# A change to a kernel

A Trainium2 kernel in raw Bass. Each change is traced through the code before it is run; then its result is given, and at the end why.

## The inputs

From the reference program:

~~~python
D_MODEL = 1024
BATCH = 1
SEQ = 512
DEPTH = 1
CHUNK = 64
QBLK = 128
ATT_HEADS = 16
ATT_HEAD_DIM = 64
ATT_WIDTH = ATT_HEADS * ATT_HEAD_DIM
POOL_WINDOWS = (2, 4, 8, 16)
POOL_GROUPS = len(POOL_WINDOWS)
POOL_WIDTH = D_MODEL
POOL_GROUP_DIM = POOL_WIDTH // POOL_GROUPS
SSM_EXPAND = 2
SSM_INNER = SSM_EXPAND * D_MODEL
SSM_HEAD_DIM = 64
SSM_HEADS = SSM_INNER // SSM_HEAD_DIM
SSM_GROUPS = 4
SSM_HEADS_PER_GROUP = SSM_HEADS // SSM_GROUPS
SSM_STATE = 128
SSM_CONV = 4
SSM_CONV_DIM = SSM_INNER + 2 * SSM_GROUPS * SSM_STATE
N_BRANCHES = 3
N_EXPERTS = 16
N_EXPERT_GROUPS = 4
EXPERTS_PER_GROUP = N_EXPERTS // N_EXPERT_GROUPS
TOP_K = 2
EXPERT_DFF = 512
MOE_BLOCK = 256
DEEPNORM_ALPHA = (2 * DEPTH) ** 0.25
DEEPNORM_BETA = (8 * DEPTH) ** -0.25
LN_EPS = 1e-5
RMS_EPS = 1e-6
IN_SPLITS = (ATT_WIDTH, ATT_WIDTH, ATT_WIDTH, ATT_HEADS, POOL_WIDTH,
             SSM_INNER, SSM_CONV_DIM, SSM_HEADS, N_BRANCHES * D_MODEL)
IN_WIDTH = sum(IN_SPLITS)
DEPTH_2 = 2
def setup_inputs(seed=0):
    out = dict(first_inputs(seed))
    for name, value in second_inputs(seed + 1).items():
        if name != "x":
            out[name + "_2"] = value
    return out
def setup_inputs(seed=0):
    import zlib
    import numpy as np
    out = dict(_drawn_inputs(seed))
    spreads = {}
    factors = {'b_forget': 44.68,
     'pool_scale': 3.384,
     'conv_b': 8.0,
     'd_skip': 6.687,
     'ssm_norm_w': 3.836,
     'b_ada': 2.943,
     'ln_ffn_b': 2.697,
     'mla_q_norm_2': 8.0,
     'mla_kv_norm_2': 8.0,
     'ssm_log_dt_2': 61.976,
     'ssm_a_re_2': 64.0,
     'ssm_a_im_2': 55.736,
     'ssm_b_re_2': 64.0,
     'ssm_b_im_2': 64.0,
     'ssm_c_re_2': 64.0,
     'ssm_c_im_2': 64.0,
     'ssm_b_glu_2': 64.0,
     'mlp_b1_2': 8.0,
     'mlp_b2_2': 6.092,
     'mod_mix_b_2': 8.0,
     'mod_ffn_b_2': 5.072,
     'ln_mix_b_2': 3.735,
     'ln_ffn_b_2': 3.889}
    for name, (base, spread) in spreads.items():
        noise = np.random.default_rng([zlib.crc32(name.encode()), seed]).standard_normal(out[name].shape)
        drawn = base * np.exp(spread * noise) if base else spread * noise
        out[name] = __import__('jax').numpy.asarray(drawn.astype(out[name].dtype))
    for name, factor in factors.items():
        out[name] = (out[name] * factor).astype(out[name].dtype)
    return out
~~~

## The kernel

This version passes the check below. Parts that the changes do not touch are left out, as marked.

~~~python
from contextlib import ExitStack, contextmanager
import math
import concourse.bass as bass
from concourse import mybir
F32 = mybir.dt.float32
I32 = mybir.dt.int32
F32R = mybir.dt.float32r
ALU = mybir.AluOpType
ACT = mybir.ActivationFunctionType
AX = mybir.AxisListType
P = 128
D = 1024
# ... lines 13 to 15 left out
STRIP = 512
FT = STRIP // P
HALF = STRIP // 2
HT = HALF // P
HEADS, HD = 16, 64
G_SSM, R_SSM, P_SSM, N_SSM = 4, 8, 64, 128
SSM_INNER = G_SSM * R_SSM * P_SSM
KG = SSM_INNER // G_SSM // P
KI = SSM_INNER // P
CONV = 4
XBC_TILES = (SSM_INNER + 2 * G_SSM * N_SSM) // P
Q0, K0, V0 = 0, D, 2 * D
F0 = 3 * D
U0 = F0 + HEADS
Z0 = U0 + D
XBC0 = Z0 + SSM_INNER
B0 = XBC0 + SSM_INNER
C0 = B0 + G_SSM * N_SSM
DT0 = XBC0 + XBC_TILES * P
GATE0 = DT0 + G_SSM * R_SSM
IN_WIDTH = GATE0 + 3 * D
POOL_WINDOWS = (2, 4, 8, 16)
PAD = max(POOL_WINDOWS)
NE, EG, DFF = 16, 4, 512
KE = DFF // P
TOP = 2
NBLK = NE + (TOP * T - NE) // P
ALPHA_1 = 2 ** 0.25
LN_EPS, RMS_EPS = 1e-5, 1e-6
MLA_HEADS, NOPE, ROPE, VD = 8, 128, 64, 128
QL, KVL = 256, 128
GC, STATE = 16, 64
S5_GROUPS = D // GC
S5_TILES = S5_GROUPS * STATE // P
DF2 = 4 * D
K2 = DF2 // P
ALPHA_2 = 4 ** 0.25
NEG = -1e30
TWO_PI = 2 * math.pi
PI_SAFE = 3.1415925
PI_A = 6.28125
PI_B = 0.0019350051879882812
PI_C = TWO_PI - PI_A - PI_B
ROUND = 12582912.0
VECTORS = [
    ("c", 8), ("b_ada", 48), ("pool_scale", 8), ("conv_b", 24), ("ssm_norm_w", 16), ("ln_mix_g", 8), ("ln_mix_b", 8),
    ("conv_w", 96), ("ln_ffn_g", 8), ("ln_ffn_b", 8), ("c_2", 8), ("mla_kv_norm_2", 1), ("mla_q_norm_2", 2),
    ("mod_mix_b_2", 48), ("mod_ffn_b_2", 48), ("ssm_a_re_2", 32),
    ("mlp_b1_2", 64), ("mlp_b2_2", 16), ("ssm_a_im_2", 32), ("ssm_d_2", 8), ("ssm_b_glu_2", 8),
    ("ln_mix_g_2", 16), ("ln_mix_b_2", 16), ("ln_ffn_g_2", 16), ("ln_ffn_b_2", 16),
]
def vector_places():
    at, places = 0, {}
    for name, rows in VECTORS:
        if at % P + rows > P:
            at += P - at % P
        places[name] = (at, rows)
        at += rows
    return places, (at + P - 1) // P
class Steps:
    def __init__(self, eng, sem, base=0):
        self.eng, self.sem, self.base, self.n = eng, sem, base, 0
    def __call__(self, ins):
        ins.then_inc(self.sem, 1)
        self.n += 1
        self.eng.wait_ge(self.sem, self.base + self.n)
    def start(self, ins):
        ins.then_inc(self.sem, 1)
        self.n += 1
        return self.n
    def after(self, n):
        self.eng.wait_ge(self.sem, self.base + n)
class Kernel:
    def __init__(self, nc, stack, ins):
        self.nc, self.stack, self.ins = nc, stack, ins
        self.finished = []
        self.ps = stack.enter_context(nc.psum_tensor("banks", [P, 8, 512], F32))
    def sb(self, name, shape, dt=F32, stack=None):
        return (stack or self.stack).enter_context(self.nc.sbuf_tensor(name, shape, dt))
    @contextmanager
    def stage(self, name, *sems, primed=()):
        with ExitStack() as stack:
            s = {x: stack.enter_context(self.nc.semaphore(f"{name}_{x}")) for x in sems}
            self.primed = [s[x] for x in primed]
            with self.nc.Block() as block:
                yield block, s, lambda n, shape, dt=F32: self.sb(f"{name}_{n}", shape, dt, stack)
            self.finished = list(s.values())
    def clear(self, sp):
        for x in self.finished:
            sp.sem_clear(x)
        for x in self.primed:
            sp.sem_inc(x, 1)
def constants_stage(k):
    nc, ps = k.nc, k.ps
    places, groups = vector_places()
    k.places = places
    k.ident = k.sb("ident", [P, P])
    k.ones = k.sb("ones", [P, P])
    k.future_mask = k.sb("future_mask", [P, P])
    k.past_cap = k.sb("past_cap", [P, P])
    k.cols = k.sb("cols", [P, groups * P])
    k.eps_ln = k.sb("eps_ln", [P, 1])
    k.eps_rms = k.sb("eps_rms", [P, 1])
    k.silu_c = k.sb("silu_c", [P, 2, KD])
    k.mod = k.sb("mod", [P, 48 + 4 * 24])
    k.x = k.sb("x", [P, KD, T])
    k.neg_f = k.sb("neg_f", [HEADS, T])
    rows_of = {"conv_w": "k (j p) -> (k j) p", "ssm_a_re_2": "(j two) s -> j (two s)", "ssm_a_im_2": "(j two) s -> j (two s)"}
    with k.stage("constants", "rows_zeroed", "rows_loaded", "x_loaded", "pool_step", "consts_ready", "params_turned",
                 "params_copied", "x_turned", "x_copied", "sig_done", "vec_step") as (block, s, sb):
        rows = sb("rows", [P, groups, P])
        xt = sb("xt", [P, TB, D])
        sig = sb("sig", [P, 2, KD])
        @block.sync
        def _(sp):
            k.clear(sp)
            sp.dma_start(xt[:], k.ins["x"][0].rearrange("(b p) d -> p b d", p=P)).then_inc(s["x_loaded"], 16)
            sp.wait_ge(s["rows_zeroed"], 1)
            for name, (at, n) in places.items():
                a = k.ins[name]
                if name in ("conv_w", "ssm_a_re_2", "ssm_a_im_2"):
                    a = a[0].rearrange(rows_of[name], p=P) if name == "conv_w" else a[0].rearrange(rows_of[name], two=2)
                else:
                    a = a.rearrange("l (j p) -> (l j) p", p=P)
                sp.dma_start(rows[at % P:at % P + n, at // P, :], a).then_inc(s["rows_loaded"], 16)
        @block.gpsimd
        def _(pool):
            pool.memset(rows[:], 0.0).then_inc(s["rows_zeroed"], 1)
            pool.memset(k.ident[:], 0.0).then_inc(s["pool_step"], 1)
            pool.memset(k.ones[:], 1.0).then_inc(s["pool_step"], 1)
            pool.memset(k.future_mask[:], 0.0).then_inc(s["pool_step"], 1)
            pool.memset(k.past_cap[:], 0.0).then_inc(s["pool_step"], 1)
            pool.memset(k.eps_ln[:], LN_EPS).then_inc(s["pool_step"], 1)
            pool.memset(k.eps_rms[:], RMS_EPS).then_inc(s["pool_step"], 1)
            pool.wait_ge(s["pool_step"], 6)
            pool.affine_select(out=k.ident[:], in_=k.ident[:], compare_op=ALU.not_equal, fill=1.0, base=0,
                               pattern=[[-1, P]], channel_multiplier=1).then_inc(s["consts_ready"], 1)
            pool.affine_select(out=k.future_mask[:], in_=k.future_mask[:], compare_op=ALU.is_ge, fill=NEG, base=0,
                               pattern=[[-1, P]], channel_multiplier=1).then_inc(s["consts_ready"], 1)
            pool.affine_select(out=k.past_cap[:], in_=k.past_cap[:], compare_op=ALU.is_ge, fill=NEG, base=0,
                               pattern=[[1, P]], channel_multiplier=-1).then_inc(s["consts_ready"], 1)
        @block.tensor
        def _(pe):
            pe.wait_ge(s["consts_ready"], 3)
            pe.wait_ge(s["x_loaded"], 16)
            for c in range(KD):
                if c >= 4:
                    pe.wait_ge(s["x_copied"], c - 3)
                for b in range(TB):
                    mm = pe.transpose(ps[:, c % 4, b * P:(b + 1) * P], xt[:, b, c * P:(c + 1) * P], k.ident[:])
                mm.then_inc(s["x_turned"], 1)
            pe.wait_ge(s["rows_loaded"], 16 * len(places))
            for g in range(groups):
                mm = pe.transpose(ps[:, 4 + g // 4, (g % 4) * P:(g % 4 + 1) * P], rows[:, g, :], k.ident[:])
            mm.then_inc(s["params_turned"], 1)
        @block.scalar
        def _(act):
            for c in range(KD):
                act.wait_ge(s["x_turned"], c + 1)
                act.activation(k.x[:, c, :], ps[:, c % 4, :], ACT.Copy).then_inc(s["x_copied"], 1)
            act.wait_ge(s["params_turned"], 1)
            for g in range(0, groups, 4):
                n = min(4, groups - g) * P
                act.activation(k.cols[:, g * P:g * P + n], ps[:, 4 + g // 4, 0:n], ACT.Copy).then_inc(s["params_copied"], 1)
            act.wait_ge(s["params_copied"], (groups + 3) // 4)
            for j, name in enumerate(("c", "c_2")):
                at = places[name][0]
                act.activation(sig[:, j, :], k.cols[:, at:at + KD], ACT.Sigmoid).then_inc(s["sig_done"], 1)
        @block.vector
        def _(dve):
            dve.wait_ge(s["sig_done"], 2)
            for j, name in enumerate(("c", "c_2")):
                at = places[name][0]
                dve.tensor_tensor(k.silu_c[:, j, :], sig[:, j, :], k.cols[:, at:at + KD], ALU.mult).then_inc(s["vec_step"], 1)
    k.col = lambda name, j=0: k.cols[:, places[name][0] + j:places[name][0] + j + 1]
def strip(k, slot, kt=KD):
    return k.w[:, slot, :].rearrange("p (k n) -> p k n", k=kt)
def modulation_stage(k):
# ... lines 194 to 199 left out
    with k.stage("modulation", *names, "vec_step", "pool_step", primed=names[SLOTS:]) as (block, s, sb):
# ... lines 201 to 245 left out
        def _(act):
            done = 0
            for _, _, rounds, col, *_ in jobs:
                with act.Fori(0, rounds) as i:
                    for slot in range(SLOTS):
                        act.wait_ge(s[summed[slot]], 1 + done + i + 1)
                        act.activation(k.mod[:, bass.ds(col + (SLOTS * i + slot) * FT, FT)], ps[:, slot, 0:FT],
                                       ACT.Copy).then_inc(s[copied[slot]], 1)
# ... lines 254 to 266 left out
def norm_stage(k, name, src, dst, scale, shift):
    ps = k.ps
    with k.stage(name, "sum_done", "sq_done", "var_done", "std_done", "vec_step", "centred", "scaled", "out_done") as (block, s, sb):
# ... lines 270 to 277 left out
        def _(pe):
# ... lines 279 to 281 left out
            for c in range(KD):
                pe.wait_ge(s["sq_done"], c + 1)
# ... lines 284 to 297 left out
        def _(act):
            for c in range(KD):
                act.wait_ge(s["centred"], c + 1)
                act.activation(sq[:, c, :], xc[:, c, :], ACT.Square).then_inc(s["sq_done"], 1)
# ... lines 302 to 306 left out
def linear(k, block, s, src, pairs, x, finish, kt=KD, banks_of=None):
# ... lines 308 to 330 left out
def columns(w, first, n=STRIP):
    return w[:, bass.ds(first, n)].rearrange("(k p) n -> p k n", p=P)
class SplitProducts:
    SEMS = ("raw_loaded0", "raw_loaded1", "raw_loaded2", "raw_loaded3", "high_done", "low_done", "half_used", "x_high", "x_low")
    PRIMED = ("low_done", "half_used")
# ... lines 336 to 341 left out
    def load(self, sp, n, src, base=0):
# ... lines 343 to 347 left out
    def high(self, act, n, base=0, rounds=0):
# ... lines 349 to 354 left out
        act.activation(self.parts[:, n % 2, 0], self.raw(n), ACT.Copy).then_inc(s["high_done"], 1)
# ... lines 356 to 369 left out
class SplitLinear(SplitProducts):
# ... lines 371 to 385 left out
    def scalar(self, act, epilogue=None):
        for kk in range(KD):
            act.activation(self.x_parts[:, 0, kk], self.x[:, kk, :], ACT.Copy).then_inc(self.s["x_high"], 1)
# ... lines 389 to 443 left out
def scan_softmax(k, s, units, scores, p_tiles, pt_tiles, values, nmax, rsum, rinv):
# ... lines 445 to 499 left out
    def scalar(act, i):
# ... lines 501 to 508 left out
        def copy_turned(n):
# ... lines 510 to 513 left out
            act.activation(pt_tiles[:, n % 2, 0:(b + 1) * P], ps[:, 3 + n % 2, 0:(b + 1) * P], ACT.Copy).then_inc(s["turned_copied"], 1)
# ... lines 515 to 521 left out
def attention_stage(k, o):
    ps, w_in = k.ps, k.ins["w_in"][0]
    pairs = HEADS // 2
    with k.stage("attention", "w_loaded", "q_done", "k_done", "v_done", "qkv_copied", "f_picked", "picked_used", *SOFTMAX, primed=("exp_done", "o_copied", "qkv_copied", "scores_done", "v_done", "weighed")) as (block, s, sb):
# ... lines 526 to 565 left out
        def _(act):
            with act.Fori(0, pairs) as i:
                act.wait_ge(s["q_done"], i + 1)
                act.wait_ge(s["weighed"], 1 + len(units) * i)
                act.activation(qt[:], ps[:, 6, :], ACT.Copy, scale=HD ** -0.5).then_inc(s["qkv_copied"], 1)
                act.wait_ge(s["k_done"], i + 1)
                act.activation(kt[:], ps[:, 7, :], ACT.Copy).then_inc(s["qkv_copied"], 1)
                act.wait_ge(s["v_done"], 1 + i + 1)
                act.activation(v[:], ps[:, 6, :].rearrange("p (b n) -> p b n", b=TB), ACT.Copy).then_inc(s["qkv_copied"], 1)
                scalar(act, i)
        @block.vector
        def _(dve):
            with dve.Fori(0, pairs) as i:
                dve.wait_ge(s["scores_done"], 1 + len(units) * i)
                for hh in range(2):
                    dve.tensor_scalar(picked[:, hh, :], k.neg_f[:], k.ident[0:HEADS, bass.ds(2 * i + hh, 1)], None,
# ... lines 582 to 585 left out
                dve.tensor_copy(o[:, bass.ds(i, 1), :], ps[:, 5:6, :]).then_inc(s["o_copied"], 1)
def ssm_stage(k, ys):
# ... lines 588 to 592 left out
    with k.stage("ssm", "w_loaded", "z_loaded", "small_loaded", "dt_done", "tile_done", "tile_copied", "conv_done", "sig_done",
                 "act_done", "z_done", "z_sig", "z_gated", "zeroed", "d_loaded", "wend_in", "a_ready", "vec_step", "act_step", "acs_ready", "small_turned", "small_copied",
                 "turned", "turned_copied", "ends_done", "ends_copied", "decay_done", "xw_ready", "cb_done", "cb_copied", "state_done", "state_ready",
                 "row_done", "row_seen", "seg_ready", "seg_exp", "row_exp", "scores_ready", "y_done", "y_read", "sq_done",
                 "ms_done", "std_done", "group_done", primed=("group_done", "ms_done", "tile_done", "z_done")) as (block, s, sb):
# ... lines 598 to 624 left out
        def wcols(i, tile, j):
            at = (16 + i) if tile == 0 else (20 + i) if tile == 1 else KG * i + tile - 2
            first = convb0 if j is None else conv0 + j * XBC_TILES
            return k.cols[:, bass.ds(first + at, 1)]
# ... lines 629 to 650 left out
        def _(pe):
            with pe.Fori(0, G_SSM) as i:
# ... lines 653 to 721 left out
                for f in range(KG):
                    pe.wait_ge(s["sq_done"], KG * i + f + 1)
# ... lines 724 to 726 left out
        def _(act):
            act.wait_ge(s["small_loaded"], 32)
            act.activation(a_log[:], a_log[:], ACT.Exp).then_inc(s["a_ready"], 1)
            with act.Fori(0, G_SSM) as i:
# ... lines 731 to 734 left out
                for c in range(NC):
# ... lines 736 to 738 left out
                    act.activation(u[:, c % 2, CONV - 1:], ps[:, c, :], ACT.Copy).then_inc(s["tile_copied"], 1)
                    if c >= 1:
                        act.wait_ge(s["conv_done"], NC * i + c)
                        act.activation(sig[:, (c - 1) % 2, :], acc[:, (c - 1) % 2, :], ACT.Sigmoid).then_inc(s["sig_done"], 1)
                act.wait_ge(s["conv_done"], NC * (i + 1))
                act.activation(sig[:, (NC - 1) % 2, :], acc[:, (NC - 1) % 2, :], ACT.Sigmoid).then_inc(s["sig_done"], 1)
                act.wait_ge(s["small_turned"], i + 1)
                act.activation(small[:], ps[:, 6, 0:2 * TB * H].rearrange("p (j c h) -> p j c h", j=2, c=TB), ACT.Copy).then_inc(s["small_copied"], 1)
                act.wait_ge(s["ends_done"], i + 1)
                act.activation(ends[:], ps[:, 7, 0:TB * H].rearrange("p (c h) -> p c h", c=TB), ACT.Copy).then_inc(s["ends_copied"], 1)
# ... lines 749 to 754 left out
                for n in range(1 + TB):
                    act.wait_ge(s["turned"], (1 + TB) * i + n + 1)
                    dst = bt[:] if n == 0 else xt[:, n - 1, :].rearrange("p (b n) -> p b n", b=KG)
                    act.activation(dst, ps[:, 4 + n % 2, :].rearrange("p (b n) -> p b n", b=TB), ACT.Copy).then_inc(s["turned_copied"], 1)
                act.wait_ge(s["cb_done"], i + 1)
                act.activation(cb[:], ps[:, 6, :].rearrange("p (b n) -> p b n", b=TB), ACT.Copy).then_inc(s["cb_copied"], 1)
# ... lines 761 to 771 left out
                for f in range(KG):
# ... lines 773 to 775 left out
                    act.activation(sq[:, f % 2, :], z[:, f, :], ACT.Square).then_inc(s["sq_done"], 1)
# ... lines 777 to 779 left out
        def _(dve):
# ... lines 781 to 785 left out
            with dve.Fori(0, G_SSM) as i:
                step = Steps(dve, s["vec_step"], VEC_STEPS * i)
                dve.wait_ge(s["dt_done"], i + 1)
                step(dve.tensor_scalar(dt[:], ps[0:H, 7, :], dt_bias[:, bass.ds(i, 1)], None, ALU.add))
# ... lines 790 to 801 left out
                step(dve.tensor_scalar(t1[:], dt[:], a_log[:, bass.ds(i, 1)], -1.0, ALU.mult, ALU.mult))
# ... lines 803 to 810 left out
                def silu(c):
                    dve.wait_ge(s["sig_done"], NC * i + c + 1)
# ... lines 813 to 861 left out
                for h in range(H):
# ... lines 863 to 874 left out
                    if h % 2:
# ... lines 876 to 878 left out
                        step(dve.scalar_tensor_tensor(out=xbc[:, 2 + f, :], in0=xbc[:, 2 + f, :], scalar=d_col[:, bass.ds(KG * i + f, 1)],
# ... lines 880 to 883 left out
                for f in range(KG):
                    at = k.places["ssm_norm_w"][0] + KG * i + f
                    dve.scalar_tensor_tensor(out=ys[:, bass.ds(KG * i + f, 1), :], in0=z[:, f:f + 1, :], scalar=k.cols[:, bass.ds(at, 1)],
# ... lines 887 to 943 left out
def pool_stage(k, pooled):
    ps, w_in = k.ps, k.ins["w_in"][0]
    with k.stage("pool", "zeroed", "counted", "recip", "copied", "pooled_done", "vec_step", *LINEAR, primed=LINEAR_PRIMED) as (block, s, sb):
        u = sb("u", [P, KD, PAD + T])
        a, b = sb("a", [P, PAD + T]), sb("b", [P, PAD + T])
        count = sb("count", [P, len(POOL_WINDOWS), PAD])
# ... lines 950 to 954 left out
        def _(pool):
# ... lines 956 to 961 left out
            for g, w in enumerate(POOL_WINDOWS):
                pool.tensor_scalar(count[:, g, :], pos[:], float(w), None, ALU.min).then_inc(s["counted"], 1)
        @block.scalar
        def _(act):
            for c in range(KD):
                act.wait_ge(done[c // FT], 1 + c % FT + 1)
                act.activation(u[:, c, PAD:], ps[:, c, :], ACT.Copy).then_inc(free[c // FT], 1)
        @block.vector
        def _(dve):
            step = Steps(dve, s["vec_step"])
            dve.wait_ge(s["counted"], len(POOL_WINDOWS))
            step(dve.reciprocal(count[:], count[:]))
            for c in range(KD):
# ... lines 975 to 984 left out
                step(dve.tensor_tensor(src[:, PAD:2 * PAD], src[:, PAD:2 * PAD], count[:, g, :], ALU.mult))
# ... lines 986 to 1032 left out
def residual_stage(k, name, w, x, alpha, gate):
    ps = k.ps
    with k.stage(name, "vec_step", *SplitProducts.SEMS, primed=SplitProducts.PRIMED) as (block, s, sb):
# ... lines 1036 to 1116 left out
def dispatch_stage(k, m):
    ps = k.ps
    BIG = float(2 * NBLK * P)
    with k.stage("dispatch", "consts_ready", "pos_done", "vec_step", "h_turned", "h_copied", "h_stored", "zeros_stored",
# ... lines 1121 to 1142 left out
        def _(pool):
# ... lines 1144 to 1154 left out
            for j in range(2):
                for b in range(TB):
                    pool.indirect_dma_start(m.slot_token, bass.IndirectOffsetOnAxis(ap=m.slots[j][:, b:b + 1], axis=0),
# ... lines 1158 to 1177 left out
        def _(act):
            for n in range(2 * TB):
                act.wait_ge(s["h_turned"], n + 1)
                act.activation(ht[:, n // 2, n % 2 * 512:(n % 2 + 1) * 512], ps[:, 2 + n % 4, :], ACT.Copy).then_inc(s["h_copied"], 1)
# ... lines 1182 to 1216 left out
class Dispatch:
    def __init__(self, k, stack):
# ... lines 1219 to 1226 left out
        self.tokens_stored, self.gathered, self.y_gathered = (
            k.stack.enter_context(k.nc.semaphore(n)) for n in ("tokens_stored", "gathered", "y_gathered"))
def experts_stage(k, m):
    ps = k.ps
    w1, w3, w2 = k.ins["w_exp_gate"][0], k.ins["w_exp_up"][0], k.ins["w_exp_down"][0]
    with k.stage("experts", "index_loaded", "loaded0", "loaded1", "loaded2", "x_turned", "x_copied", "gate_done", "up_done",
                 "sig_done", "gated", "hidden_done", "hidden_turned", "hidden_copied", "down_done", "index_used", "y_copied0", "y_copied1", "y_stored", "zeroed", "x_free",
                 primed=("gate_done", "up_done", "down_done", "x_turned", "x_copied", "hidden_turned", "y_copied0",
# ... lines 1235 to 1245 left out
        def _(sp):
            k.clear(sp)
            blocks = in_use(sp)
            with sp.Fori(0, NBLK) as n, sp.If(n < blocks):
                e = sp.value_load(m.plan[0:1, bass.ds(n, 1)], min_val=0, max_val=NE - 1)
                sp.wait_ge(s["index_used"], 1 + n)
                sp.dma_start(index[:], m.slot_token[bass.ds(n * P, P), :]).then_inc(s["index_loaded"], 16)
                sp.wait_ge(s["gate_done"], 1 + n)
                sp.dma_start(strip(k, 0), w1[bass.ds(e, 1)].rearrange("e (k p) n -> p (e k) n", p=P)).then_inc(s["loaded0"], 16)
                sp.wait_ge(s["up_done"], 1 + n)
                sp.dma_start(strip(k, 1), w3[bass.ds(e, 1)].rearrange("e (k p) n -> p (e k) n", p=P)).then_inc(s["loaded1"], 16)
                sp.wait_ge(s["down_done"], 1 + 2 * n)
                sp.dma_start(strip(k, 2, KE), w2[bass.ds(e, 1)].rearrange("e (k p) n -> p (e k) n", p=P)).then_inc(s["loaded2"], 16)
        @block.gpsimd
        def _(pool):
            pool.memset(zeros[:], 0.0).then_inc(s["zeroed"], 1)
            blocks = in_use(pool)
            with pool.Fori(0, NBLK) as n, pool.If(n < blocks):
                pool.wait_ge(s["index_loaded"], 16 * (n + 1))
                pool.wait_ge(s["x_turned"], 1 + n)
                pool.sem_inc(s["x_free"], 1)
                pool.indirect_dma_start(xg[:], None, m.h_rows, bass.IndirectOffsetOnAxis(ap=index[:], axis=0)).then_inc(m.gathered, 16)
                pool.wait_ge(m.gathered, 16 * (n + 1))
                pool.sem_inc(s["index_used"], 1)
# ... lines 1270 to 1299 left out
        def _(act):
            blocks = in_use(act)
            with act.Fori(0, NBLK) as n, act.If(n < blocks):
                act.wait_ge(s["x_turned"], 1 + n + 1)
                act.wait_ge(s["up_done"], 1 + n)
                act.activation(xt[:, 0:4, :], ps[:, 0, :].rearrange("p (c n) -> p c n", c=4), ACT.Copy).then_inc(s["x_copied"], 1)
                act.wait_ge(s["gate_done"], 1 + n + 1)
                act.wait_ge(s["hidden_done"], 1 + n)
                act.activation(sig[:], ps[:, 2, :], ACT.Sigmoid).then_inc(s["sig_done"], 1)
                act.wait_ge(s["hidden_turned"], 1 + n + 1)
                act.wait_ge(s["down_done"], 1 + 2 * n)
                act.activation(ht[:], ps[:, 4, :].rearrange("p (c n) -> p c n", c=KE), ACT.Copy).then_inc(s["hidden_copied"], 1)
                act.wait_ge(s["down_done"], 1 + 2 * n + 1)
                act.wait_ge(s["y_stored"], 1 + 16 * n)
                act.activation(y[:, 0:STRIP], ps[:, 5, :], ACT.Copy).then_inc(s["y_copied0"], 1)
                act.wait_ge(s["y_copied0"], 1 + n + 1)
                act.wait_ge(s["y_copied1"], 1 + n + 1)
                act.dma_start(m.y_rows[bass.ds(n * P, P), :], y[:]).then_inc(s["y_stored"], 16)
            act.wait_ge(s["zeroed"], 1)
            with act.Fori(0, NBLK) as n, act.If(n >= blocks):
                act.dma_start(m.y_rows[bass.ds(n * P, P), :], zeros[:]).then_inc(s["y_stored"], 16)
            act.wait_ge(s["y_stored"], 1 + 16 * NBLK)
        @block.vector
        def _(dve):
            blocks = in_use(dve)
            with dve.Fori(0, NBLK) as n, dve.If(n < blocks):
# ... lines 1326 to 1328 left out
                dve.wait_ge(s["sig_done"], n + 1)
# ... lines 1330 to 1337 left out
def combine_stage(k, m, gate):
    ps = k.ps
    with k.stage("combine", "weighed", "turned", "scaled", "vec_step", "added") as (block, s, sb):
# ... lines 1341 to 1346 left out
        def _(pool):
            for b in range(TB):
                for j in range(2):
                    pool.indirect_dma_start(rows[j][:, b, :], None, m.y_rows,
                                            bass.IndirectOffsetOnAxis(ap=m.slots[j][:, b:b + 1], axis=0)).then_inc(m.y_gathered, 16)
# ... lines 1352 to 1371 left out
        def _(act):
            for c in range(KD):
# ... lines 1374 to 1376 left out
                act.activation(t[:, c % 2, :], ps[:, c, :], ACT.Copy, scale=k.mod[:, gate + c:gate + c + 1]).then_inc(s["scaled"], 1)
def output_stage(k, out):
    ps = k.ps
    with k.stage("output", "turned", "copied", "stored") as (block, s, sb):
# ... lines 1381 to 1390 left out
        def _(act):
            for n in range(2 * TB):
                act.wait_ge(s["turned"], n + 1)
                act.activation(xt[:, n // 2, n % 2 * 512:(n % 2 + 1) * 512], ps[:, n % 4, :], ACT.Copy).then_inc(s["copied"], 1)
# ... lines 1395 to 1424 left out
def latent_stage(k, cq, ckv, k_pe, cos, sin):
# ... lines 1426 to 1428 left out
    with k.stage("latent", "loaded", "freq_ready", "pos_ready", "angle_done", "vec_step", "sin_done", "proj_done", "sq_done", "ms_done",
# ... lines 1430 to 1448 left out
        def _(pe):
# ... lines 1450 to 1458 left out
            for j, (_, first, n, _) in enumerate(NORMS):
                pe.wait_ge(s["sq_done"], first + n)
# ... lines 1461 to 1464 left out
        def _(act):
# ... lines 1466 to 1468 left out
            for c in range(3):
                act.wait_ge(s["proj_done"], c + 1)
                act.activation(sq[:, c, :], ps[:, 1 + c, :], ACT.Square).then_inc(s["sq_done"], 1)
# ... lines 1472 to 1506 left out
def latent_attention_stage(k, cq, ckv, k_pe, cos, sin, o):
# ... lines 1508 to 1510 left out
    with k.stage("latent_attention", "w_loaded", "qn_done", "qp_done", "kn_done", "v_done", "copied", "q_turned", "rope_step", *SOFTMAX, primed=("copied", "exp_done", "o_copied", "scores_done", "v_done", "weighed")) as (block, s, sb):
# ... lines 1512 to 1525 left out
        def _(sp):
            k.clear(sp)
            with sp.Fori(0, MLA_HEADS) as i:
                sp.wait_ge(s["v_done"], 1 + i)
                sp.dma_start(wq[:], columns(k.ins["mla_w_qb_2"][0], i * (NOPE + ROPE), NOPE + ROPE)).then_inc(s["w_loaded"], 16)
                sp.dma_start(wkv[:], k.ins["mla_w_kvb_2"][0][:, bass.ds(i * (NOPE + VD), NOPE + VD)]).then_inc(s["w_loaded"], 16)
# ... lines 1532 to 1551 left out
        def _(act):
            with act.Fori(0, MLA_HEADS) as i:
                act.wait_ge(s["qn_done"], i + 1)
                act.wait_ge(s["weighed"], 1 + TB * i)
                act.activation(qn[:], ps[:, 6, :], ACT.Copy, scale=scale).then_inc(s["copied"], 1)
                act.wait_ge(s["kn_done"], i + 1)
                act.activation(kn[:], ps[:, 6, :], ACT.Copy).then_inc(s["copied"], 1)
                act.wait_ge(s["v_done"], 1 + i + 1)
                act.activation(v[:], ps[:, 7, :].rearrange("p (b n) -> p b n", b=TB), ACT.Copy).then_inc(s["copied"], 1)
                scalar(act, i)
        @block.vector
        def _(dve):
            with dve.Fori(0, MLA_HEADS) as i:
# ... lines 1565 to 1572 left out
                dve.tensor_copy(o[:, bass.ds(i, 1), :], ps[:, 5:6, :]).then_inc(s["o_copied"], 1)
def mlp_stage(k, name, layer, first):
# ... lines 1575 to 1581 left out
    with k.stage(name, "h_done", "consts_done", "relu_done", "squared", "hidden_high", "hidden_low", "vec_step", *SplitProducts.SEMS,
                 primed=SplitProducts.PRIMED + ("relu_done", "squared", "hidden_high", "hidden_low", "vec_step")) as (block, s, sb):
# ... lines 1584 to 1591 left out
        def _(sp):
            k.clear(sp)
            with sp.Fori(0, STEPS) as i:
                for n in range(N):
                    if n < UP:
                        src = columns(w1, i * (HK * P) + n * HALF, HALF)
                    else:
                        g, chunk = (n - UP) // 2, (n - UP) % 2
                        src = w2[bass.ds(i * (HK * P) + chunk * D, D), g * HALF:(g + 1) * HALF].rearrange("(k p) n -> p k n", p=P)
# ... lines 1601 to 1618 left out
        def _(act):
            for c in range(KD):
# ... lines 1621 to 1625 left out
                act.activation(h_parts[:, 0, c], h[:, c % 2, :], ACT.Copy).then_inc(s["x_high"], 1)
            with act.Fori(0, STEPS) as i:
                def high(n):
                    mul.high(act, n, N * i, N // 4 * i)
                def relu(n):
                    act.wait_ge(s["half_used"], 1 + N * i + n + 1)
                    for c in range(n * HT, (n + 1) * HT):
                        act.wait_ge(s["squared"], 1 + HK * i + max(c - 1, 0))
                        act.activation(r[:, c % 2, :], ps[:, bank_of(n, c % HT), :], ACT.Relu,
                                       bias=k.cols[:, bass.ds(b1 + HK * i + c, 1)]).then_inc(s["relu_done"], 1)
                def hidden_high(n):
                    if n == 0:
                        act.wait_ge(s["half_used"], 1 + N * i)
                    for c in range(n * HT, (n + 1) * HT):
                        act.wait_ge(s["squared"], 1 + HK * i + c + 1)
                        act.activation(hidden[:, 0, c], q[:, c % 2, :], ACT.Copy).then_inc(s["hidden_high"], 1)
# ... lines 1642 to 1651 left out
        def _(dve):
# ... lines 1653 to 1656 left out
            with dve.Fori(0, STEPS) as i:
# ... lines 1658 to 1667 left out
                def add(n):
                    g = (n - UP) // 2
                    dve.wait_ge(s["half_used"], 1 + N * i + n + 1)
                    for c in range(g * HT, (g + 1) * HT):
                        step(dve.tensor_scalar(h[:, c % 2, :], ps[:, bank_of(n, c % HT), :], bias2[:, bass.ds(KD * i + c, 1)],
                                               k.mod[:, gate + c:gate + c + 1], ALU.add, ALU.mult))
                        step(dve.scalar_tensor_tensor(out=k.x[:, c, :], in0=k.x[:, c, :], scalar=keep[:, bass.ds(i, 1)],
# ... lines 1675 to 1694 left out
class S5Tables:
    def __init__(self, sb):
# ... lines 1697 to 1699 left out
        self.b_t = sb("b_t", [P, 2, KD, P])
        self.c_t = sb("c_t", [P, 3, KD, P])
def s5_tables_stage(k, tab):
    ps = k.ps
    J = S5_TILES
    with k.stage("s5_tables", "loaded", "exp_done", "vec_step", "b_ready", "c_ready", "zeroed", "b_turned", "b_copied", "c_turned", "c_copied") as (block, s, sb):
# ... lines 1706 to 1731 left out
        def _(pool):
            pool.memset(b_bd[:], 0.0).then_inc(s["zeroed"], 1)
            pool.memset(tab.turn_a[:, 0, :, 0:1], 1.0).then_inc(s["zeroed"], 1)
            pool.memset(tab.turn_a[:, 1, :, 0:1], 0.0).then_inc(s["zeroed"], 1)
        @block.scalar
        def _(act):
# ... lines 1738 to 1740 left out
            act.activation(tab.mag[:], t1[:], ACT.Exp).then_inc(s["exp_done"], 1)
# ... lines 1742 to 1744 left out
            for n in range(2 * KD):
                if n % 4 == 0:
                    act.wait_ge(s["b_turned"], n // 4 + 1)
                    act.activation(tab.b_t[:, n // 8, n % 8:n % 8 + 4, :], ps[:, n // 4, :].rearrange("p (b n) -> p b n", b=4),
                                   ACT.Copy).then_inc(s["b_copied"], 1)
            for n in range(4):
# ... lines 1751 to 1753 left out
                if n < 2:
                    act.activation(tab.c_t[:, 0, at:at + 4, :], src, ACT.Copy).then_inc(s["c_copied"], 1)
                act.activation(tab.c_t[:, 1 if n < 2 else 2, at:at + 4, :], src, ACT.Copy, scale=-1.0).then_inc(s["c_copied"], 1)
        @block.tensor
        def _(pe):
            pe.wait_ge(s["b_ready"], 4)
            for n in range(2 * KD):
                mm = pe.transpose(ps[:, n // 4, n % 4 * P:(n % 4 + 1) * P],
                                  b_bd[:, n // 8, n % 8 * 4:n % 8 * 4 + 4, :].rearrange("p j c -> p (j c)"), k.ident[:])
                if n % 4 == 3:
                    mm.then_inc(s["b_turned"], 1)
            pe.wait_ge(s["c_ready"], 4)
            for n in range(2 * KD):
                mm = pe.transpose(ps[:, 4 + n // 4, n % 4 * P:(n % 4 + 1) * P], c_bd[:, n // 8, n % 8, :], k.ident[:])
                if n % 4 == 3:
                    mm.then_inc(s["c_turned"], 1)
        @block.vector
        def _(dve):
            step = Steps(dve, s["vec_step"])
            dve.wait_ge(s["exp_done"], 1)
            step(dve.tensor_tensor(angle[:], li, dt[:], ALU.mult))
            step(dve.tensor_tensor(t1[:], lr, dt[:], ALU.mult))
            reduced_angle(step, dve, rs[:], turns[:], angle[:], 0.0)
            reduced_angle(step, dve, rc[:], turns[:], angle[:], math.pi / 2)
            dve.wait_ge(s["exp_done"], 4)
            step(dve.tensor_tensor(t1[:], tab.mag[:], rc[:], ALU.mult))
            step(dve.tensor_scalar(t1[:], t1[:], -1.0, None, ALU.add))
            step(dve.tensor_tensor(t2[:], tab.mag[:], rs[:], ALU.mult))
            step(dve.tensor_tensor(c_re[:], t1[:], lr, ALU.mult))
            step(dve.tensor_tensor(turns[:], t2[:], li, ALU.mult))
            step(dve.tensor_tensor(c_re[:], c_re[:], turns[:], ALU.add))
            step(dve.tensor_tensor(c_im[:], t2[:], lr, ALU.mult))
            step(dve.tensor_tensor(turns[:], t1[:], li, ALU.mult))
            step(dve.tensor_tensor(c_im[:], c_im[:], turns[:], ALU.subtract))
            step(dve.tensor_tensor(t1[:], lr, lr, ALU.mult))
            step(dve.tensor_tensor(t2[:], li, li, ALU.mult))
            step(dve.tensor_tensor(t1[:], t1[:], t2[:], ALU.add))
            step(dve.reciprocal(t1[:], t1[:]))
            step(dve.tensor_tensor(c_re[:], c_re[:], t1[:], ALU.mult))
            step(dve.tensor_tensor(c_im[:], c_im[:], t1[:], ALU.mult))
            def over(m, n):
                return m.rearrange("p (j o) -> p j o", o=1).to_broadcast([P, J, n])
            dve.wait_ge(s["zeroed"], 3)
            for out, (a, b), op in ((0, (c_re, c_im), ALU.subtract), (1, (c_im, c_re), ALU.add)):
                step(dve.tensor_tensor(b_out[:], b_raw[:, 0], over(a[:], GC), ALU.mult))
                step(dve.tensor_tensor(b_tmp[:], b_raw[:, 1], over(b[:], GC), ALU.mult))
                for half in range(2):
                    rows = slice(half * STATE, (half + 1) * STATE)
                    dve.tensor_tensor(b_bd[rows, out, :, half * GC:(half + 1) * GC], b_out[rows], b_tmp[rows], op).then_inc(s["b_ready"], 1)
                dve.wait_ge(s["b_ready"], 2 * out + 2)
            step(dve.tensor_reduce(odd[:, 1:2], k.ident[:].rearrange("p (j two c) -> p j two c", two=2, c=GC)[:, :, 1, :], AX.XY, ALU.add))
            step(dve.tensor_scalar(odd[:, 0:1], odd[:, 1:2], -1.0, 1.0, ALU.mult, ALU.add))
            for j in range(2):
                for half in range(2):
                    dve.tensor_scalar(c_bd[:, j, :, half * STATE:(half + 1) * STATE], c_raw[:, j], odd[:, half:half + 1], None,
                                      ALU.mult).then_inc(s["c_ready"], 1)
            def times(out, n, at, a, first):
                re, im = a[:, 0, :, first:first + n], a[:, 1, :, first:first + n]
                wr, wi = (a[:, j, :, at - 1:at].to_broadcast([P, J, n]) for j in range(2))
                ore, oim = out[:, 0, :, at:at + n], out[:, 1, :, at:at + n]
                step(dve.tensor_tensor(ore, re, wr, ALU.mult))
                step(dve.tensor_tensor(tmp[:, :, 0:n], im, wi, ALU.mult))
                step(dve.tensor_tensor(ore, ore, tmp[:, :, 0:n], ALU.subtract))
                step(dve.tensor_tensor(oim, re, wi, ALU.mult))
                step(dve.tensor_tensor(tmp[:, :, 0:n], im, wr, ALU.mult))
                step(dve.tensor_tensor(oim, oim, tmp[:, :, 0:n], ALU.add))
            for j, m in enumerate((rc, rs)):
                step(dve.tensor_copy(tab.turn_b[:, j, :, 0:1], m[:].rearrange("p (j o) -> p j o", o=1)))
            n = 1
            while n < SB:
                times(tab.turn_b, n, n, tab.turn_b, 0)
                n *= 2
            for j in range(2):
                step(dve.tensor_copy(tab.turn_a[:, j, :, 1:2], tab.turn_b[:, j, :, SB - 1:SB]))
            n = 1
            while n < T // SB:
                times(tab.turn_a, n, n + 1, tab.turn_a, 1)
                n *= 2
def s5_scan_stage(k, tab, u, g):
    ps = k.ps
    NT = S5_TILES // KD
    GELU = 2 * math.sqrt(2 / math.pi)
# ... lines 1836 to 1842 stand in the diff
        w, m = sb("w", [P, 2, T]), sb("m", [P, 2, T])
        z = sb("z", [P, 2, T])
        pr = sb("pr", [P, 2, 4, T])
        y, q = sb("y", [P, T]), sb("q", [P, T])
        @block.sync
        def _(sp):
            k.clear(sp)
# ... lines 1850 to 1866 stand in the diff
                    t = [tt[:, r, :].rearrange("p (a b) -> p a b", a=A) for r in range(2)]
                    step.start(pool.tensor_tensor(c, ar, br, ALU.mult))
                    first = step.start(pool.tensor_tensor(t[0], ai, bi, ALU.mult))
                    step.start(pool.tensor_tensor(sn, ar, bi, ALU.mult))
                    second = step.start(pool.tensor_tensor(t[1], ai, br, ALU.mult))
                    step.after(first)
                    pool.tensor_tensor(c, c, t[0], ALU.subtract).then_inc(s["table_done"], 1)
                    step.after(second)
                    pool.tensor_tensor(sn, sn, t[1], ALU.add).then_inc(s["table_done"], 1)
                    pool.wait_ge(s["table_done"], 2 * (NT * i + j + 1))
                assert step.n == TABLE_STEPS * NT
        @block.tensor
        def _(pe):
            with pe.Fori(0, KD) as i:
                pe.wait_ge(s["staged"], 3 * (i + 1))
                def inputs(j):
                    if j >= 2:
                        pe.wait_ge(s["table_used"], 1 + NT * i + j - 1)
                    else:
                        pe.wait_ge(s["table_used"], 1 + NT * i)
                    rows = slice(32 * j, 32 * j + 32)
                    for r in range(2):
                        mm = pe.matmul(ps[:, 2 * (j % 2) + r, :], bk[rows, r, :], uk[rows, :], start=True, stop=True)
                    mm.then_inc(s["bu_done"], 1)
                inputs(0)
                pe.wait_ge(s["y_out"], 1 + i)
# ... lines 1893 to 1899 stand in the diff
                    mm.then_inc(s["y_done"], 1)
# ... lines 1901 to 1906 stand in the diff
                act.activation(q[:], q[:], ACT.Sigmoid, scale=GELU).then_inc(s["sig_done"], 1)
        @block.vector
        def _(dve):
            with dve.Fori(0, KD) as i:
                step = Steps(dve, s["vec_step"], VEC * i)
                for j in range(NT):
                    c, sn = turn[:, j % 2, 0, :], turn[:, j % 2, 1, :]
                    br, bi = ps[:, 2 * (j % 2), :], ps[:, 2 * (j % 2) + 1, :]
                    dve.wait_ge(s["table_done"], 2 * (NT * i + j + 1))
                    dve.wait_ge(s["bu_done"], NT * i + j + 1)
                    step.start(dve.tensor_tensor(w[:, 0, :], c, br, ALU.mult))
                    re = step.start(dve.tensor_tensor(m[:, 0, :], sn, bi, ALU.mult))
                    step.start(dve.tensor_tensor(w[:, 1, :], c, bi, ALU.mult))
                    dve.tensor_tensor(m[:, 1, :], sn, br, ALU.mult).then_inc(s["table_used"], 1)
                    step.after(re)
                    re = step.start(dve.tensor_tensor(w[:, 0, :], w[:, 0, :], m[:, 0, :], ALU.add))
                    dve.wait_ge(s["table_used"], 1 + NT * i + j + 1)
                    im = step.start(dve.tensor_tensor(w[:, 1, :], w[:, 1, :], m[:, 1, :], ALU.subtract))
                    mag = tab.mag[:, bass.ds(NT * i + j, 1)].to_broadcast([P, T])
                    step.after(re)
                    re = step.start(dve.tensor_tensor_scan(z[:, 0, :], mag, w[:, 0, :], 0.0, ALU.mult, ALU.add))
                    step.after(im)
                    im = step.start(dve.tensor_tensor_scan(z[:, 1, :], mag, w[:, 1, :], 0.0, ALU.mult, ALU.add))
                    if j >= 2:
                        dve.wait_ge(s["y_done"], NT * i + j - 1)
                    step.after(re)
                    step.start(dve.tensor_tensor(pr[:, j % 2, 0, :], c, z[:, 0, :], ALU.mult))
                    step.start(dve.tensor_tensor(pr[:, j % 2, 3, :], sn, z[:, 0, :], ALU.mult))
                    step.after(im)
                    dve.tensor_tensor(pr[:, j % 2, 1, :], sn, z[:, 1, :], ALU.mult)
                    dve.tensor_tensor(pr[:, j % 2, 2, :], c, z[:, 1, :], ALU.mult).then_inc(s["products_done"], 1)
                dve.wait_ge(s["y_done"], NT * (i + 1))
                dve.wait_ge(s["g_done"], 1 + i)
                dve.scalar_tensor_tensor(out=y[:], in0=uk[:], scalar=k.cols[:, bass.ds(k.places["ssm_d_2"][0] + i, 1)], in1=ps[:, 4, :],
                                         op0=ALU.mult, op1=ALU.add).then_inc(s["y_out"], 1)
                dve.wait_ge(s["y_out"], 1 + i + 1)
                dve.wait_ge(s["sq_done"], i + 1)
                step(dve.tensor_scalar(q[:], q[:], 0.044715, 1.0, ALU.mult, ALU.add))
                dve.tensor_tensor(q[:], q[:], y[:], ALU.mult).then_inc(s["inner_done"], 1)
                dve.wait_ge(s["sig_done"], i + 1)
                dve.tensor_tensor(g[:, bass.ds(i, 1), :], y[:].rearrange("p (o t) -> p o t", o=1), q[:].rearrange("p (o t) -> p o t", o=1),
                                  ALU.mult).then_inc(s["g_done"], 1)
                assert step.n == VEC, step.n
def project_stage(k, name, w, dst):
    ps = k.ps
    with k.stage(name, "copied", *SplitProducts.SEMS, primed=SplitProducts.PRIMED) as (block, s, sb):
        lin = SplitLinear(k, block, s, sb, w, k.h)
        @block.scalar
        def _(act):
            def copy(n):
                act.wait_ge(s["half_used"], 1 + n + 1)
                for c in range(n * HT, (n + 1) * HT):
                    act.activation(dst[:, c, :], ps[:, c, :], ACT.Copy).then_inc(s["copied"], 1)
            lin.scalar(act, copy)
        @block.vector
        def _(dve):
            lin.vector(dve)
def glu_stage(k, g, z):
    ps, w = k.ps, k.ins["ssm_w_glu_2"][0]
    with k.stage("glu", "sig_done", "gated", *SplitProducts.SEMS, primed=SplitProducts.PRIMED) as (block, s, sb):
        lin = SplitLinear(k, block, s, sb, w, g)
        sig = sb("sig", [P, 2, T])
        @block.scalar
        def _(act):
            def sigmoid(n):
                act.wait_ge(s["half_used"], 1 + n + 1)
                for c in range(n * HT, (n + 1) * HT):
                    if c >= 2:
                        act.wait_ge(s["gated"], c - 1)
                    act.activation(sig[:, c % 2, :], ps[:, c, :], ACT.Sigmoid, bias=k.col("ssm_b_glu_2", c)).then_inc(s["sig_done"], 1)
            lin.scalar(act, sigmoid)
        @block.vector
        def _(dve):
            def gated(n):
                for c in range(n * HT, (n + 1) * HT):
                    dve.wait_ge(s["sig_done"], c + 1)
                    dve.tensor_tensor(z[:, c, :], g[:, c, :], sig[:, c % 2, :], ALU.mult).then_inc(s["gated"], 1)
            lin.vector(dve, gated)
def second_block(k, dump):
    col = lambda name, layer: (lambda c: k.col(name, layer * KD + c))
    for layer in range(2):
        mix, ffn = 48 + 48 * layer, 72 + 48 * layer
        with ExitStack() as branch:
# ... lines 1990 to 1999 left out
            else:
                g = sb("g", [P, KD, T])
                with ExitStack() as scan:
                    u = k.sb("u", [P, KD, T], stack=scan)
                    project_stage(k, "s5_in", k.ins["ssm_w_in_2"][0], u)
                    tab = S5Tables(lambda n, shape: k.sb(n, shape, stack=scan))
                    s5_tables_stage(k, tab)
                    s5_scan_stage(k, tab, u, g)
# ... lines 2008 to 2087 left out
~~~

## The check

Each version is built for the chip and then run in the instruction-level simulator with its race detector on. The run must end, and the outputs must be finite and agree with the reference within bounds. A version can fail by a data race, a semaphore race, a deadlock, NaN or inf, wrong values, a read of memory that it has not written, or a refusal by the build. The simulator fills memory that was never written with NaN and refuses most reads of bytes that still belong to an earlier tile.

## Change 1, to the kernel above

~~~diff
--- before.py
+++ after.py
@@ -1836,7 +1836,7 @@
     VEC, TABLE_STEPS = NT * 9 + 1, 6
     A = T // 32
     with k.stage("s5_scan", "staged", "bu_done", "table_step", "table_done", "vec_step", "products_done", "table_used", "y_done", "y_out",
-                 "sq_done", "inner_done", "sig_done", "g_done", primed=("g_done", "table_used", "y_out")) as (block, s, sb):
+                 "sq_done", "inner_done", "sig_done", "g_done", primed=("g_done", "table_used", "y_out", "products_done", "products_done")) as (block, s, sb):
         uk, bk, ck = sb("uk", [P, T]), sb("bk", [P, 2, P]), sb("ck", [P, 3, P])
         ta, tb = sb("ta", [P, 2, A]), sb("tb", [P, 2, 32])
         turn, tt = sb("turn", [P, 2, 2, T]), sb("tt", [P, 2, T])
@@ -1850,17 +1850,12 @@
         @block.gpsimd
         def _(pool):
             with pool.Fori(0, KD) as i:
-                pool.wait_ge(s["y_out"], 1 + i)
-                pool.tensor_copy(uk[:], u[:, bass.ds(i, 1), :].rearrange("p o t -> p (o t)")).then_inc(s["staged"], 1)
-                pool.tensor_copy(bk[:], tab.b_t[:, :, bass.ds(i, 1), :].rearrange("p r o n -> p r (o n)")).then_inc(s["staged"], 1)
-                pool.tensor_copy(ck[:], tab.c_t[:, :, bass.ds(i, 1), :].rearrange("p r o n -> p r (o n)")).then_inc(s["staged"], 1)
                 step = Steps(pool, s["table_step"], TABLE_STEPS * NT * i)
                 for j in range(NT):
                     tile = bass.ds(NT * i + j, 1)
                     step(pool.tensor_copy(ta[:], tab.turn_a[:, :, tile, 0:A].rearrange("p r o a -> p r (o a)")))
                     step(pool.tensor_copy(tb[:], tab.turn_b[:, :, tile, :].rearrange("p r o b -> p r (o b)")))
-                    if j >= 2:
-                        pool.wait_ge(s["products_done"], NT * i + j - 1)
+                    pool.wait_ge(s["products_done"], 2 + NT * i + j - 1)
                     ar, ai = (ta[:, r, :].rearrange("p (a b) -> p a b", b=1).to_broadcast([P, A, 32]) for r in range(2))
                     br, bi = (tb[:, r:r + 1, :].to_broadcast([P, A, 32]) for r in range(2))
                     c, sn = (turn[:, j % 2, r, :].rearrange("p (a b) -> p a b", a=A) for r in range(2))
@@ -1893,7 +1888,7 @@
                 for j in range(NT):
                     if j + 1 < NT:
                         inputs(j + 1)
-                    pe.wait_ge(s["products_done"], NT * i + j + 1)
+                    pe.wait_ge(s["products_done"], 2 + NT * i + j + 1)
                     rows = slice(32 * j, 32 * j + 32)
                     for n, r in enumerate((0, 1, 2, 2)):
                         mm = pe.matmul(ps[rows, 4, :], ck[:, r, 32 * j:32 * j + 32], pr[:, j % 2, n, :], start=(n == 0), stop=(n == 3))
@@ -1901,6 +1896,10 @@
         @block.scalar
         def _(act):
             with act.Fori(0, KD) as i:
+                act.wait_ge(s["y_out"], 1 + i)
+                act.activation(uk[:], u[:, bass.ds(i, 1), :].rearrange("p o t -> p (o t)"), ACT.Copy).then_inc(s["staged"], 1)
+                act.activation(bk[:], tab.b_t[:, :, bass.ds(i, 1), :].rearrange("p r o n -> p r (o n)"), ACT.Copy).then_inc(s["staged"], 1)
+                act.activation(ck[:], tab.c_t[:, :, bass.ds(i, 1), :].rearrange("p r o n -> p r (o n)"), ACT.Copy).then_inc(s["staged"], 1)
                 act.wait_ge(s["y_out"], 1 + i + 1)
                 act.activation(q[:], y[:], ACT.Square).then_inc(s["sq_done"], 1)
                 act.wait_ge(s["inner_done"], i + 1)
~~~

### Trace

**Step 1. Hunks in order.**
- Hunk 1: `primed=` gains `"products_done"` twice. This touches only the value that `k.clear(sp)` puts on that semaphore.
- Hunk 2: the pool loses its `y_out` wait and the three copies into `uk`, `bk`, `ck`. `if j >= 2: wait j - 1` becomes an unconditional `pool.wait_ge(s["products_done"], 2 + NT * i + j - 1)`. The buffer that depends on it is `turn`.
- Hunk 3: the PE's wait becomes `2 + NT * i + j + 1`, guarding its reads of `pr`.
- Hunk 4: the scalar engine takes over the `y_out` wait and the three copies, each incrementing `staged`.

**Step 2. Constants.** `S5_TILES = 64*64/128 = 32` and KD = 8, so NT = 4. The loop over i has 8 trips with 32 products in all. `TABLE_STEPS = 6` still matches two `step` calls and four `step.start` calls; the removed copies used `staged`, not `table_step`, so the assertion holds at 24.

**Step 3. Operands of the moved copies.** `uk` is [128, 512], `bk` is [128, 2, 128] and `ck` is [128, 3, 128], all fp32 in SBUF. The sources `u`, `tab.b_t` and `tab.c_t` are fp32 in SBUF, filled by earlier stages. ACTIVATE accepts SBUF operands, and Copy keeps the shapes. `bass.ds(i, 1)` uses the scalar engine's own loop variable. Nothing illegal appears here.

**Step 4. Does the scalar engine overwrite `uk`, `bk` or `ck` too early?** At i = 0, `y_out >= 1` comes from priming. At i = 1 the wait is `y_out >= 2`, raised by the vector instruction that reads `uk[:]` in round 0. That instruction follows `dve.wait_ge(s["y_done"], NT * (i + 1))`, so all four PE tiles have read `ck`. The vector engine also needed `bu_done` up to 4, so the reads of `bk` and `uk` by `inputs` are finished. At i = 7 the wait is 8, raised in round 6. The PE's `staged >= 3 * (i + 1)` counts three increments from a single engine. The vector engine's own read of `uk` is reached through `y_done`, which follows `staged`. The copies are safe.

**Step 5. Does moving them make a cycle?** In round i the scalar engine copies first, then waits `y_out >= 2 + i`. The PE gets `staged`, runs `inputs(0)`, and the vector engine goes on to `y_out`, `inner_done` and, after `sig_done`, `g_done`. The next scalar wait, `y_out >= 1 + (i+1)`, was already met inside round i. No event is requested before it can occur. `q` keeps its guard: the vector engine waits `g_done >= 1 + i` before producing the `y` that permits the next Square.

**Step 6. Does the pool overwrite `turn` now that `y_out` no longer holds it?** With both primes counted:
- i=0, j=0: wait 1, no product needed.
- i=0, j=1: wait 2, no product needed.
- i=0, j=2: wait 3, product 0 finished, which frees slot 0.
- i=0, j=3: wait 4, product 1 finished, which frees slot 1.
- i=1, j=0: wait 5, products 0 to 2 finished, and slot 0 was last read by product 2.
- i=1, j=1: wait 6, product 3 finished, which frees slot 1.
- i=7, j=3: wait 2+28+2 = 32, products 0 to 29 finished, and product 29 was the last reader of slot 1.

The increment sits on the last reader of `c`, and the vector queue is strict FIFO. `ta` and `tb` are rewritten only after `step.after(second)` and the closing `table_done` wait; the latter also covers `tt`. So the `turn` data stay intact with this count.

**Step 7. The PE's wait.** Tile 0 waits 3, which is two primes plus product 0. Tile 31 waits 2+28+3+1 = 34, which is two primes plus 32 products. The final value is 34, so this count does not hang. A late prime would only make these waits stricter.

**Step 8. Are both primes ordered before the vector engine's first increment?** `clear` runs `sp.sem_inc(x, 1)` over `g_done, table_used, y_out, products_done, products_done`, as two separate increments on the sync queue. The pool's first wait is `products_done >= 1`, and the first of them alone satisfies it. The pool then builds table 0 and raises `table_done` to 2. The PE needs `staged` (from `y_out >= 1`) and `table_used >= 1`, both primed earlier in the sync list. The vector engine can then finish product 0 and raise `products_done`. No wait on that path requires the second prime. The printed sync program is only `k.clear(sp)`, so nothing later in it supplies an order either.

**Step 9. Which wait becomes ambiguous?** The pool at i=0, j=1 waits for 2. The value 2 can be prime 1 plus prime 2, or prime 1 plus product 0. Engines run their own streams and meet only through semaphores, so both are possible histories. The PE's wait for 3 likewise admits prime 1, prime 2, product 0 or prime 1, product 0, product 1. In the second history the pool passed its wait for 2 on product 0, which allowed table 1 and product 1.

**Step 10. Do the original three primes share this trait?** For `y_out` the sole prime is what the scalar engine's first wait needs, so every later vector increment comes after it. For `table_used` the PE's first wait consumes the sole prime before `bu_done`. `g_done` is waited on by the vector engine itself before it increments. Each of those is ordered; only the doubled prime has a second increment loose from its partner engine.

**Step 11. Does the ambiguity also break data?** At the pool's wait for 3, both primes supply at most 2, so product 0 is needed under either history. The same holds for the PE at 3. No stale `turn` or `pr` follows, and values would agree with the reference.

**Step 12. Weighing.** Moved copies, table slots, counts and loop progress all close. What stays open is that prime 2 and the vector increment of `products_done` are unordered, while the pool's wait for 2 can be met by either. In an ordinary run the two sync increments come long before product 0, so a detector that joins whatever has already arrived could stay silent. A detector that orders by what each wait guarantees should report it. The forecast is a semaphore race on `products_done`, with a clean run as the main alternative.

Verdict before the run: it fails with a semaphore race (chance of passing: 39 in 100).

### Result

The version failed with a semaphore race.

~~~text
SemaphoreRace: DVE (I-9530) increments semaphore 243:s5_scan_products_done from 2 to 3 and is not ordered after Pool (I-9291)'s wait for it >= 2, which can be met by SP (I-9217) (incremented it to 2) and also by this update: on hardware the wait may pass after either.
~~~

## Trying a fix

Steps 8 and 9 found this fault. SP's I-9217 is the second prime; DVE's I-9530, product 0, lacks an order after it or Pool's I-9291, `products_done >= 2` at i=0, j=1. Pool must therefore observe both primes before raising any `table_done`.

~~~diff
--- before.py
+++ after.py
@@ -1850,4 +1850,5 @@
         @block.gpsimd
         def _(pool):
+            pool.wait_ge(s["products_done"], 2)
             with pool.Fori(0, KD) as i:
                 step = Steps(pool, s["table_step"], TABLE_STEPS * NT * i)
~~~

Only the two primes can meet the new wait, since product 0 needs `table_done` from Pool. Every vector increment then follows the wait and both increments that the later wait for 2 counts, so that wait is safe too. Both primes come from SP without a dependency, so no deadlock arises, and the totals stay 32 for Pool and 34 for PE. The remaining risk is a hidden fault in the moved copies or in Pool's running ahead into the next round. Chance of passing: 90 in 100.

The patched version passed the check.

The pass confirms that the added wait for 2 closes the race, and the moved copies raised no second fault; the patched version was not run on a chip. It cures the fault by adding a real order, and gives up only the pool's start of table 0 before the second prime. "Pool must therefore observe both primes" is too strict: a vector wait for 2 before product 0 would order them too.

## Why change 1 failed

The deciding rule comes from the message: an update that could also meet a wait has to be ordered after it. It is enough, too, that the update is ordered after the increments which the wait counted. Before the change `products_done` was not primed and the pool waited only from `j >= 2`, so every wait counted products of one engine alone.

By the code, a chip would not be harmed: tiles 0 and 1 use fresh `turn` slots, and the pool's or PE's wait for 3 needs product 0 whichever way the primes land. A late prime only delays.

The trace in hindsight. Steps 8 and 9 decided it. The wait values recount correctly: 1, 2, 3, 4 in round 0, 5 and 6 at the start of round 1, 32 for the pool and 34 for the PE at the last tile. Step 12 left open that a detector might stay silent when both primes had already arrived; the message closes that, since SP had brought the value to 2 and the race was still reported. The patched version keeps the moved copies and all of these counts, and its pass agrees with steps 4 and 5, which found the copies safe and free of a cycle.

To carry over. When a semaphore is primed by more than one, check whether the prime is one increment or several. If it is several, a wait that counts the last of them can also be met by another engine's increment, unless that increment is ordered after the wait or after all the increments that the wait counted.
